# A change to a kernel

A Trainium2 kernel in raw Bass. Each change is traced through the code before it is run; then its result is given, and at the end why.

## The inputs

From the reference program:

~~~python
D_MODEL = 1024
BATCH = 1
SEQ = 1024
DEPTH = 1
HEAD_DIM = 64
GDN_HEADS = 6
GDN_DIM = GDN_HEADS * HEAD_DIM
GDN_CONV = 4
GDN_CHUNK = 64
NSA_HEADS = 6
NSA_KV_HEADS = 2
NSA_GROUP = NSA_HEADS // NSA_KV_HEADS
NSA_DIM = NSA_HEADS * HEAD_DIM
NSA_KV_DIM = NSA_KV_HEADS * HEAD_DIM
CMP_STRIDE = 16
CMP_LEN = 2 * CMP_STRIDE
SEL_BLOCK = 64
SEL_TOPK = 8
WINDOW = 512
Q_BLOCK = 128
CONV_CH = 256
CONV_WIDTH = 31
MIX_DIM = GDN_DIM + NSA_DIM + CONV_CH
D_FF = 2816
FFN_CONV = 3
ROPE_THETA = 10000.0
EPS = 1e-6
NEG = -1e30
FORCE = 1e4
SPLIT_SIZES = (GDN_DIM, GDN_DIM, GDN_DIM, GDN_DIM, GDN_HEADS, GDN_HEADS,
               NSA_DIM, NSA_KV_DIM, NSA_KV_DIM, NSA_KV_DIM, NSA_KV_DIM, NSA_KV_DIM, NSA_KV_DIM,
               3 * NSA_HEADS, 2 * CONV_CH)
IN_DIM = sum(SPLIT_SIZES)
kernel_name = "hybrid_gdn_nsa_conformer_block"
_drawn_inputs = setup_inputs
def setup_inputs(seed: int = 0) -> dict:
    key = jax.random.key(seed)
    ks = jax.random.split(key, 26)
    f32 = jnp.float32
    nrm = lambda k, shape, sc: jax.random.normal(k, shape, f32) * sc
    gain = lambda k, n: 1.0 + 0.05 * jax.random.normal(k, (DEPTH, n), f32)
    dt = jnp.exp(jax.random.uniform(ks[10], (DEPTH, GDN_HEADS), f32, math.log(1e-3), math.log(1e-1)))
    return {
        "x": jax.random.normal(ks[0], (BATCH, SEQ, D_MODEL), f32),
        "positions": (jnp.arange(SEQ, dtype=jnp.int32)[None, :]
                      + jax.random.randint(ks[1], (BATCH, 1), 0, SEQ, dtype=jnp.int32)),
        "norm_mix_pre": gain(ks[2], D_MODEL),
        "norm_mix_post": gain(ks[3], D_MODEL),
        "norm_ffn_pre": gain(ks[4], D_MODEL),
        "norm_ffn_post": gain(ks[5], D_MODEL),
        "w_in": nrm(ks[6], (DEPTH, D_MODEL, IN_DIM), D_MODEL ** -0.5),
        "w_out": nrm(ks[7], (DEPTH, MIX_DIM, D_MODEL), MIX_DIM ** -0.5),
        "gdn_conv_w": nrm(ks[8], (DEPTH, GDN_CONV, 3 * GDN_DIM), GDN_CONV ** -0.5),
        "gdn_a_log": jnp.log(jax.random.uniform(ks[9], (DEPTH, GDN_HEADS), f32, 1.0, 16.0)),
        "gdn_dt_bias": dt + jnp.log(-jnp.expm1(-dt)),
        "gdn_norm_g": gain(ks[11], HEAD_DIM),
        "nsa_cmp_wk": nrm(ks[12], (DEPTH, CMP_LEN, HEAD_DIM, HEAD_DIM), (CMP_LEN * HEAD_DIM) ** -0.5),
        "nsa_cmp_wv": nrm(ks[13], (DEPTH, CMP_LEN, HEAD_DIM, HEAD_DIM), (CMP_LEN * HEAD_DIM) ** -0.5),
        "nsa_cmp_pe_k": nrm(ks[14], (DEPTH, CMP_LEN, HEAD_DIM), 0.02),
        "nsa_cmp_pe_v": nrm(ks[15], (DEPTH, CMP_LEN, HEAD_DIM), 0.02),
        "cc_dw_w": nrm(ks[16], (DEPTH, CONV_WIDTH, CONV_CH), CONV_WIDTH ** -0.5),
        "cc_dw_b": nrm(ks[17], (DEPTH, CONV_CH), 0.02),
        "cc_ln_g": gain(ks[18], CONV_CH),
        "cc_ln_b": nrm(ks[19], (DEPTH, CONV_CH), 0.02),
        "ffn_w_up": nrm(ks[20], (DEPTH, D_MODEL, 2 * D_FF), D_MODEL ** -0.5),
        "ffn_conv_w": nrm(ks[21], (DEPTH, FFN_CONV, 2 * D_FF), FFN_CONV ** -0.5),
        "ffn_w_down": nrm(ks[22], (DEPTH, D_FF, D_MODEL), D_FF ** -0.5),
    }
def setup_inputs(seed=0):
    import zlib
    import numpy as np
    out = dict(_drawn_inputs(seed))
    spreads = {}
    factors = {'nsa_cmp_pe_k': 22.322, 'nsa_cmp_pe_v': 4.584, 'cc_dw_b': 3.027, 'cc_ln_b': 5.28}
    for name, (base, spread) in spreads.items():
        noise = np.random.default_rng([zlib.crc32(name.encode()), seed]).standard_normal(out[name].shape)
        drawn = base * np.exp(spread * noise) if base else spread * noise
        out[name] = __import__('jax').numpy.asarray(drawn.astype(out[name].dtype))
    for name, factor in factors.items():
        out[name] = (out[name] * factor).astype(out[name].dtype)
    return out
~~~

## The kernel

This version passes the check below. Parts that the changes do not touch are left out, as marked.

~~~python
import math
from contextlib import ExitStack
import numpy as np
import concourse.bass as bass
from concourse import mybir
F32 = mybir.dt.float32
BF16 = mybir.dt.bfloat16
I32 = mybir.dt.int32
F32R = mybir.dt.float32r
ACT = mybir.ActivationFunctionType
ALU = mybir.AluOpType
AX = mybir.AxisListType
P = 128
S = 1024
D = 1024
NT = S // P
KD = D // P
HD = 64
GH = 6
GDIM = GH * HD
CH = 64
NH = 6
KV = 2
GRP = NH // KV
# ... lines 25 to 34 left out
NF = DFF // P
# ... lines 36 to 62 left out
    def view(self, at, shape, dtype=F32):
        words = int(np.prod(shape)) // (2 if dtype == BF16 else 1)
        v = self.arena[:, at:at + words]
        if dtype != F32:
            v = v.bitcast(dtype)
        if len(shape) > 1:
            names = " ".join(f"d{i}" for i in range(len(shape)))
            v = v.rearrange(f"p ({names}) -> p {names}", **{f"d{i}": n for i, n in enumerate(shape)})
        return v
# ... lines 72 to 76 left out
class Count:
    def __init__(self, sem):
        self.sem, self.n = sem, 0
    def up(self, ins):
        ins.then_inc(self.sem, 1)
        self.n += 1
        return ins
    def settle(self, eng):
        eng.wait_ge(self.sem, self.n)
SPLIT_W = 1.0 / 64
def inv_freq():
    return (1.0 / (np.float32(THETA) ** (np.arange(0, HD, 2, dtype=np.float32) / np.float32(HD)))).astype(np.float32)
PC_GMIX, PC_GFFN, PC_GCONV, PC_CCW, PC_CCB, PC_LNG, PC_LNB, PC_GNG = 0, 8, 16, 52, 114, 116, 118, 120
# ... lines 90 to 107 left out
GROUPS = [(t, kind, kv) for t in range(NT) for kind in (1, 0) for kv in range(KV)]
# ... lines 109 to 112 left out
    for t, kind, kv in GROUPS:
# ... lines 114 to 124 left out
def ring(sizes, ends):
    at, places, after = 0, [], []
    for i, (n, r) in enumerate(sizes):
        for end in ends[:r + 1]:
            if at < end < at + n:
                at = end
        if at + n > ends[r]:
            at = 0
# ... lines 133 to 162 left out
)
_next = {name: iter(steps) for name, steps in THREADS.items()}
MIX = [next(_next[name]) for name in ORDER]
assert not any(list(left) for left in _next.values())
HT = NT // 2
LATE = {
    "n_ph": ("pcol_tp", 3),
    "n_cv": ("prow_zeroed", 1),
    "n_ou": ("pos_zeroed", 1),
    "qkv_st": ("prow_in", 224),
    "qk_in0": ("pos_in", 64),
    "kc_hi": ("rope_arg", 2),
    "kc_lo": ("pool_own", 4),
# ... lines 176 to 229 left out
def build(nc, a, out, scratch, qkv_mid):
    ctx = ExitStack()
    with ctx:
        sem_names = {}
        def sem(name):
            if name not in sem_names:
                sem_names[name] = ctx.enter_context(nc.semaphore(name))
            return sem_names[name]
        def late(name, value=0):
            early, base = LATE[name]
            return sem(early), base + value
        arena_at = -(-nc.sbuf_base // 32) * 32
        arena = ctx.enter_context(nc.sbuf_tensor("arena", [P, 53200], F32))
        R = Regions(arena)
# ... lines 244 to 246 left out
        def rounded(name, at, shape):
            return shaped(nc.alloc_sbuf_tensor_at(name, [P, math.prod(shape)], F32R, offset=arena_at + 4 * at), shape)
        def plain(name, at, shape):
            return shaped(nc.alloc_sbuf_tensor_at(name, [P, math.prod(shape)], F32, offset=arena_at + 4 * at), shape)
        psum = ctx.enter_context(nc.psum_tensor("psum", [P, 8, 512], F32))
# ... lines 252 to 280 left out
        qs = [rounded(f"qs{t}", q_tile(t), [NH, 2, HD]) for t in range(NT)]
        qsf = [plain(f"qsf{t}", q_tile(t), [NH, 2 * HD]) for t in range(NT)]
        ks_at = (49760, 27136)
        ks = [rounded(f"ks{s}", ks_at[s], [2 * KV, 2, HD]) for s in range(2)]
        ksf = [plain(f"ksf{s}", ks_at[s], [2 * KV, 2 * HD]) for s in range(2)]
        kT = rounded("kT", 32864, [2 * KV, S])
        v_p = rounded("v_p", 36960, [NT, 2, KV * HD])
        v_q = [rounded(f"v_q{kind}", w, [NT, KV * HD]) for kind, w in enumerate((39008, 28672))]
        qkt = [R.view(w, [9, P]) for w in (26624, 48224)]
        kcat = R.view(20480, [2, S])
        vcat = R.view(22528, [2, S])
        cacc = R.view(46176, [2, S])
        tmc = [R.view(48224 + 768 * s, [384]) for s in range(2)]
        tms = [R.view(48224 + 768 * s + 384, [384]) for s in range(2)]
# ... lines 295 to 297 left out
        at = [50272]
        def small(shape, dtype=F32):
            words = int(np.prod(shape))
            if dtype == BF16:
                words = (words + 1) // 2
            v = R.view(at[0], shape, dtype)
            at[0] += words
            assert at[0] <= 53200
            return v
# ... lines 307 to 309 left out
        EG = small([NT * GH])
        ED = small([NT * GH])
        EGL = small([NT, 2, 3])
# ... lines 313 to 318 stand in the diff
        pcol = small([3 * P])
        eps_c = small([1])
        eps_w = small([1])
        stat_a = small([NT * GH])
        stat_b = small([NT * GH])
        assert at[0] <= 53200 - 2 * HT * P
# ... lines 325 to 334 left out
        lnr = small([NT])
        ones_c = small([1])
        gng = small([1])
# ... lines 338 to 345 stand in the diff
        forced = small([4, NSLC])
        scored = small([4, NSLC])
        small([-at[0] % 8])
        kcs = rounded("kcs", at[0], [KV, CH])
        small([KV, CH])
# ... lines 351 to 357 left out
        selT = small([KV, P], BF16)
# ... lines 359 to 367 left out
        def mix2(shape, dtype=F32):
            w = int(np.prod(shape)) // (2 if dtype == BF16 else 1)
            v_ = R.view(m2[0], shape, dtype)
            m2[0] += w
            return v_
# ... lines 373 to 377 left out
        blk_of = mix1([S], BF16)
# ... lines 379 to 414 left out
        ck_rows = [slice(CH * kv, CH * kv + NCMP) for kv in range(KV)]
        kct = rounded("kct", 24576 + 2 * GDIM, [2, HD])
        kctf = plain("kctf", 24576 + 2 * GDIM, [2 * HD])
        kdec = [mix2([GH, HD]) for _ in range(2)]
        nwq = [mix2([3, 4, CH])]
        assert m2[0] <= 44128
        def mix2r(name, shape):
            mix2(shape)
            return rounded(name, m2[0] - math.prod(shape), shape)
        m2[0] = 27776
        qstk = [mix2r(f"qstk{kv}", [GRP, P]) for kv in range(KV)]
        assert m2[0] <= 28672
        m2[0] = 20480
        pt_p = [mix2r(f"pt_p{c}", [GDIM]) for c in range(2)]
        pt_q = [mix2r(f"pt_q{c}", [GDIM]) for c in range(2)]
        ot = mix2([GRP, P])
        assert m2[0] <= 22528
        m2[0] = 22528
        uu = [mix2([GH, HD]) for _ in range(2)]
        nwq.append(mix2([3, 4, CH]))
        QTc = [mix2([GH, CH])]
        assert m2[0] <= 24576
        m2[0] = 46176
        QTc.append(mix2([GH, CH]))
        csc = mix2([NH, CH])
        oacc = mix2([NH, HD])
        otmp = mix2([NH, HD])
        cmpg = mix2([NSLC, NSLC])
# ... lines 443 to 522 left out
        nsa_nt = [s for s in MIX if s[0] == "NT"]
# ... lines 524 to 527 left out
        def nt_at(step):
            if step in nsa_p3:
                return 3, sem("n_p3m"), sem("n_p3"), nsa_p3.index(step)
            return 6, sem("n_ptm"), sem("n_pt"), pt_use(step)
        def nt_turned(eng, step):
            _, turned, _, u = nt_at(step)
            eng.wait_ge(turned, u + 1)
        def probs(u):
            t, kind, _ = GROUPS[u // GRP]
            k0, k1 = key_blocks(t, kind)
# ... lines 538 to 541 left out
        for t, kind, _ in GROUPS:
            k0, k1 = key_blocks(t, kind)
# ... lines 544 to 548 left out
        LO, HI = slice(0, CH), slice(CH, P)
# ... lines 550 to 576 left out
        def mixer_constants(pool, own, part):
# ... lines 578 to 601 left out
            elif part == CONST_PARTS - 1:
                keep(causal, [[-1, P]], 0, 1, NEG)
                keep(far, [[1, P]], 0, -1, NEG, ALU.is_gt)
                keep(cmask, [[P, NT], [-STRIDE, CH]], -(CLEN - 1), 1, NEG)
                keep(blk_of, [[1, S]], 0, -SLC, 0.0)
                keep(blk_of, [[-1, S]], SLC - 1, SLC, 0.0)
                own.settle(pool)
                for i in range(4):
                    for half, rows in enumerate((LO, HI)):
                        cur = 2 * (4 + i) + half
                        for c0, c1, value in ((0, 1, FORCE), (cur - 1, cur + 1, FORCE), (cur + 1, NSLC, -1.0)):
                            if c0 < c1:
                                fill(forced[rows, i, c0:c1], value)
                                fill(scored[rows, i, c0:c1], 0.0)
                own.settle(pool)
                pool.memset(rank, 0.0).then_inc(sem("mix_consts"), 1)
            elif part in (1, 4):
                rows = LO if part == 1 else HI
                keep(maskD[rows], [[1, CH]], 0, -1, NEG)
                keep(Ic[rows], [[1, CH]], 0, -1, 1.0, ALU.not_equal)
# ... lines 622 to 642 left out
        def mixer_pool(pool):
            def I1():
# ... lines 645 to 649 left out
                pool.tensor_tensor(o[:, 0, :], c_[:, 0, :], s_[:, 1, :], ALU.subtract).then_inc(sem("kc_rot"), 1)
# ... lines 651 to 682 left out
            def Nc1(t):
# ... lines 684 to 687 left out
            def add(t, n):
                if n == 0:
                    pool.wait_ge(sem("n_ot"), t + 1)
                else:
                    pool.wait_ge(sem("n_pt"), pt_use(("Nb", t, 0)) + 1)
                pool.tensor_tensor(oacc, oacc, otmp, ALU.add).then_inc(sem("n_acc"), 1)
            def Nc3(t):
                add(t, 0)
            def Nb(t, kind):
# ... lines 697 to 714 left out
        def mixer_act(act):
            flat = lambda x: x.rearrange("p h d -> p (h d)")
# ... lines 717 to 728 left out
            def I3():
                act.wait_ge(sem("kcT_mm"), 1)
                act.activation(kcs.rearrange("p k c -> p (k c)"), psum[:, 2, 256:256 + KV * CH], ACT.Copy).then_inc(sem("kcT_out"), 1)
            def I4():
                act.wait_ge(sem("vc_mm"), 1)
                act.wait_ge(sem("kc_zero"), 2)
                for kv, rows in enumerate(ck_rows):
                    vc = psum[rows, 3, HD:2 * HD]
                    for p in range(kv, kv + 2):
                        act.activation(vcbd[rows, p, HD * kv:HD * kv + HD], vc, ACT.Copy).then_inc(sem("vc_out"), 1)
                    act.activation(cv[rows], vc, ACT.Copy).then_inc(sem("vc_out"), 1)
            def A1a(t):
                act.wait_ge(sem("g_qk"), t + 1)
                for i in range(2):
                    act.activation(flat(sq)[:, GDIM * i:GDIM * i + GDIM], psum[:, i, 0:GDIM], ACT.Square).then_inc(sem("g_sq"), 1)
            def A1s(t):
# ... lines 745 to 747 left out
                act.activation(rs, rs, ACT.Exp, scale=-0.5).then_inc(sem("g_rs"), 1)
            def A1b(t):
                act.wait_ge(sem("g_v"), t + 1)
                act.activation(flat(vt), psum[:, 0, 0:GDIM], ACT.Copy).then_inc(sem("g_vt"), 1)
            def A2a(t):
                act.wait_ge(sem("g_t1"), t + 1)
                act.activation(kTn, psum[:, 1, 0:GDIM].rearrange("p (h c) -> p h c", h=3), ACT.Copy).then_inc(sem("g_kT"), 1)
            def A2b(t):
                act.wait_ge(sem("g_t2"), 2 * t + 2)
                act.activation(flat(qT), psum[:, 1, 0:GDIM], ACT.Copy).then_inc(sem("g_qT"), 1)
            def A3a(t):
                act.wait_ge(sem("g_D"), t + 1)
                act.activation(flat(DTc), psum[:, 0, 0:GDIM], ACT.Exp).then_inc(sem("g_DT"), 1)
            def A4(t):
                act.wait_ge(sem("g_uwm"), 2 * t + 1)
                act.activation(flat(uu[t % 2]), psum[:, 0, 0:GDIM], ACT.Copy).then_inc(sem("g_uw"), 1)
                act.wait_ge(sem("g_uwm"), 2 * t + 2)
                act.activation(nwq[t % 2][:, :, 0:4:3], psum[:, 1, 0:GDIM].rearrange("p (h c d) -> p h c d", h=3, c=2), ACT.Copy, scale=-1.0).then_inc(sem("g_uw"), 1)
            def C1(t, c):
# ... lines 767 to 771 left out
                act.activation(flat(on)[rows], psum[rows, 2, 0:GDIM], ACT.Copy).then_inc(sem("c_oc"), 1)
                act.activation(flat(sq2)[rows], psum[rows, 2, 0:GDIM], ACT.Square).then_inc(sem("c_sq"), 1)
            def C1s(t):
                act.wait_ge(sem("c_ss"), t + 1)
                act.activation(rs2, ss2, ACT.Ln, bias=eps_c, scale=1.0 / HD).then_inc(sem("c_ln"), 1)
                act.wait_ge(sem("c_ln"), t + 1)
                act.activation(rs2, rs2, ACT.Exp, scale=-0.5).then_inc(sem("c_rs"), 1)
            def Nq(t, kv):
                act.wait_ge(sem("n_ptm"), pt_use(("Nq", t, kv)) + 1)
                act.activation(qstk[kv].rearrange("p g c -> p (g c)"), psum[:, 6, 0:GDIM], ACT.Copy).then_inc(sem("n_pt"), 1)
            def Nc1(t):
                act.wait_ge(sem("n_csc"), t + 1)
                act.activation(flat(csc), flat(csc), ACT.Exp).then_inc(sem("n_cex"), 1)
            def Nc2(t):
                u = pt_use(("Nc2", t))
                act.wait_ge(sem("n_ptm"), u + 1)
                act.activation(ptc.rearrange("p h c -> p (h c)"), psum[:, 6, 0:GDIM], ACT.Copy).then_inc(sem("n_pt"), 1)
            def Nidx(t):
                act.wait_ge(sem("n_ptm"), pt_use(("Nidx", t)) + 1)
                act.activation(selT[0:NSLC], psum[0:NSLC, 6, 0:2 * P].rearrange("p (k c) -> p k c", k=KV), ACT.Copy).then_inc(sem("n_pt"), 1)
            def Nx(t, kind, h):
                k0, k1 = key_blocks(t, kind)
                u = s_use(t, kind, h)
                n = (k1 - k0) * P
                act.wait_ge(sem("n_mx"), u + 1)
                if p_after[u] is not None:
                    t_, kind_, kv_ = GROUPS[p_after[u] // GRP]
                    nt_turned(act, ("NT", t_, kind_, kv_, key_blocks(t_, kind_)[1] - 1))
                act.activation(probs(u), s_psum(u, n), ACT.Exp,
                               bias=nmx[:, u % 2:u % 2 + 1], accum_out=psums[:, NH * kind + h:NH * kind + h + 1]).then_inc(sem("n_exp"), 1)
            def NT_(*of):
                x = nsa_nt.index(("NT",) + of)
                nt_turned(act, ("NT",) + of)
                act.activation(pt_p[x % 2], psum[:, nt_at(("NT",) + of)[0], 0:GDIM], ACT.Copy, scale=SPLIT_W).then_inc(late("n_ph")[0], 1)
            def Nu(t, kind, kv):
                rows = (LO, HI)[kv]
                act.wait_ge(sem("n_om"), GROUPS.index((t, kind, kv)) + 1)
                act.activation(flat(ot)[rows], psum[LO, 7, 0:GDIM], ACT.Copy).then_inc(late("n_ou")[0], 1)
            def No(t):
                act.wait_ge(sem("n_ptm"), pt_use(("No", t)) + 1)
                tok = slice(t * P, (t + 1) * P)
                act.activation(mix[:, 3:6, tok], psum[:, 6, 0:GDIM].rearrange("p (h c) -> p h c", h=3), ACT.Copy).then_inc(sem("n_pt"), 1)
            def WO(c):
                act.wait_ge(*late(f"wo_st{c % 2}", 16 * (c // 2 + 1)))
                if c == 2:
                    act.wait_ge(sem("n_sm"), 2 * NH * NT)
                if c == 3:
                    nt_turned(act, nsa_nt[-1])
# ... lines 820 to 824 left out
                act.activation(wo_p[c], wo_st[c % 2], ACT.Copy, scale=1.0 - SPLIT_W).then_inc(late("wo_hi")[0], 1)
# ... lines 826 to 833 left out
        def mixer_dve(v):
            flat = lambda x: x.rearrange("p h d -> p (h d)")
# ... lines 836 to 861 left out
            def A2b(t):
                v.wait_ge(sem("g_t2"), 2 * t + 2)
                v.tensor_copy(nwq[t % 2][:, :, 1:3].rearrange("p h c d -> p h (c d)"), psum[:, 0, 0:GDIM].rearrange("p (h c) -> p h c", h=3)).then_inc(sem("g_qgT"), 1)
            def A3a(t):
                v.wait_ge(sem("g_DTb"), t + 1)
                v.wait_ge(sem("g_kk"), t + 1)
                v.tensor_tensor(flat(LTc), psum[:, 1, 0:GDIM], flat(DTb), ALU.mult).then_inc(sem("g_LT"), 1)
            def A3b(t):
# ... lines 870 to 872 left out
                v.tensor_tensor(flat(QTc[t % 2]), psum[:, 0, 0:GDIM], flat(DTb), ALU.mult).then_inc(sem("g_QTc"), 1)
# ... lines 874 to 880 left out
            def X(t, l):
                v.wait_ge(sem("g_Xm"), 4 * t + l)
                v.wait_ge(sem("g_X"), 5 * t + l)
                v.tensor_tensor(flat(Xc), psum[:, 1, 0:GDIM], flat(Xc), ALU.add).then_inc(sem("g_X"), 1)
            def XT(t, l):
# ... lines 886 to 890 left out
                v.tensor_tensor(Tc, psum[:, 0, 0:GDIM].rearrange("p (h c) -> p h c", h=GH), Tc, ALU.add).then_inc(sem("g_Tc"), 1)
# ... lines 892 to 908 left out
            def C1n(t):
# ... lines 910 to 914 left out
            def C2(t):
# ... lines 916 to 918 left out
                for c in range(2):
                    tok = slice(t * P + c * CH, t * P + (c + 1) * CH)
                    v.scalar_tensor_tensor(out=mix[:, 0:3, tok], in0=psum[:, 2, 0:GDIM].rearrange("p (h c) -> p h c", h=3)[:, :, (HI, LO)[c]],
                                           scalar=gng, in1=zT[:, :, tok], op0=ALU.mult, op1=ALU.mult).then_inc(sem("c_m"), 1)
            gates = gate.rearrange("p t (h k) -> p t h k", k=3)
            heads = lambda ap: ap.rearrange("p (h d) -> p h d", h=NH)
            def Nc1(t):
                v.wait_ge(sem("n_cm"), t + 1)
                ps = heads(psum[:, 4, 0:GDIM])
# ... lines 928 to 932 left out
                v.tensor_tensor(csc, ps, bc(cmx, 2, CH), ALU.subtract).then_inc(sem("n_csc"), 1)
            def Nc1b(t):
# ... lines 935 to 938 left out
            def Nc3(t):
# ... lines 940 to 942 left out
                v.tensor_tensor(otmp, heads(psum[:, 7, 0:GDIM]), bc(gates[:, t, :, 0], 2, HD), ALU.mult).then_inc(sem("n_ot"), 1)
            def Nr(t, kv, part):
# ... lines 945 to 966 left out
            def Ns(t, kind, h):
                k0, k1 = key_blocks(t, kind)
# ... lines 969 to 973 left out
            def Nb(t, kind):
# ... lines 975 to 977 left out
                v.wait_ge(sem("n_ptm"), pt_use(("Nb", t, kind)) + 1)
                if kind and t:
                    v.wait_ge(sem("n_ptm"), pt_use(("No", t - 1)) + 1)
                elif kind == 0:
                    v.wait_ge(sem("n_acc"), 2 * t + 1)
                grouped = lambda ap: ap.rearrange("p (k g) d -> p k g d", k=KV)
                v.tensor_tensor(grouped(oacc if kind else otmp), psum[:, 6, 0:GDIM].rearrange("p (g k d) -> p k g d", g=GRP, k=KV),
                                grouped(bc(coef, 2, HD)), ALU.mult).then_inc(sem("n_pt"), 1)
            def NT_(*of):
                x = nsa_nt.index(("NT",) + of)
                bank, _, done, _ = nt_at(("NT",) + of)
                v.wait_ge(*late("n_ph", x + 1))
                v.scalar_tensor_tensor(out=pt_q[x % 2], in0=pt_p[x % 2], scalar=1.0 - 1.0 / SPLIT_W, in1=psum[:, bank, 0:GDIM],
                                       op0=ALU.mult, op1=ALU.add).then_inc(done, 1)
            def WO(c):
                if c in WO_DVE:
                    v.wait_ge(*late("wo_hi", c + 1))
                    v.tensor_tensor(wo_q[c], wo_st[c % 2], wo_p[c], ALU.subtract).then_inc(late("wo_lv")[0], 1)
            def WM(t):
                mix_split_lo(v, t)
            run(dict(WO=WO, WM=WM, I1=I1, I2=I2, C2=C2, A1r=A1r, A1n=A1n, A2b=A2b, A3a=A3a, A3b=A3b, M=M, X=X, XT=XT, B1=B1, B2=B2, C1r=C1r,
                     C1n=C1n, Nc1=Nc1, Nc1b=Nc1b, Nc3=Nc3, Nr=Nr, Ns=Ns, NT=NT_, Nb=Nb))
        def mixer_pe(pe):
            def I0():
                pe.wait_ge(sem("graw"), 1)
                pe.wait_ge(sem("mix_consts"), 1)
                pe.wait_ge(sem("cat_out"), 4)
                for i, m in enumerate((Ucum, SL, half_ones[0], half_ones[1])):
                    ins = pe.matmul(psum[:, 2, 64 * i:64 * i + 48], m, graw, start=True, stop=True)
                ins.then_inc(sem("gp_cum"), 1)
            def compress(cat, w, col, load, done):
                pe.wait_ge(sem(load), 32)
                for l in range(CLEN):
                    for rows, out_rows in zip((LO, HI), ck_rows):
# ... lines 1012 to 1014 left out
                ins.then_inc(sem(done), 1)
# ... lines 1016 to 1018 left out
            def I2():
                pe.wait_ge(*late("kc_lo", 1))
                pe.wait_ge(sem("gp_exp"), 6)
                pe.transpose(psum[:, 2, 256:256 + KV * CH], kctf, ident).then_inc(sem("kcT_mm"), 1)
# ... lines 1023 to 1029 left out
            flat = lambda x: x.rearrange("p h d -> p (h d)")
# ... lines 1031 to 1066 left out
            def per_chunk(out, lhs, rhs, start=True):
                for h in range(GH):
                    for rows in (LO, HI):
                        ins = pe.matmul(out[rows, h * CH:(h + 1) * CH], lhs[rows, h], rhs[rows, h], start=start, stop=True,
                                        skip_group_check=True)
                return ins
            def A3a(t):
# ... lines 1074 to 1077 left out
                pe.matmul(o, SL, Drhs, start=False, stop=True, skip_group_check=True).then_inc(sem("g_D"), 1)
# ... lines 1079 to 1133 left out
            def B3(t, c):
# ... lines 1135 to 1137 left out
                for h in range(GH):
                    ins = pe.matmul(psum[O_AT[c], 2, h * CH:(h + 1) * CH], QTc[t % 2][rows, h], vn[rows, h], start=False, stop=True,
                                    skip_group_check=True)
# ... lines 1141 to 1157 left out
            def Nc1(t):
# ... lines 1159 to 1165 left out
                for h in range(NH):
                    ins = pe.matmul(o[:, h], qstk[h // GRP][:, h % GRP], kcs[:, h // GRP], start=False, stop=True, skip_group_check=True)
                ins.then_inc(sem("n_cm"), 1)
            def Nc2(t):
                pt_free(("Nc2", t))
                pe.wait_ge(sem("n_pc0"), 1) if t == 0 else pe.wait_ge(sem("n_pcn"), t + 1)
                for p in range(3):
                    ins = pe.transpose(psum[:, 6, p * P:(p + 1) * P], csc.rearrange("p h c -> p (h c)")[:, p * P:(p + 1) * P], ident)
                ins.then_inc(sem("n_ptm"), 1)
            def Nc3(t):
                u = pt_use(("Nc2", t))
                pe.wait_ge(sem("n_pt"), u + 1)
                if t == 0:
                    pe.wait_ge(sem("vcbd_in"), 32)
                pe.wait_ge(*late("n_ou", 4 * t + 2))
                for p in range(3):
                    ins = pe.matmul(psum[:, 7, p * P:(p + 1) * P], ptc[:, p], vcbd[:, p], start=True, stop=True)
                ins.then_inc(late("n_cv")[0], 1)
            def Nidx(t):
                pt_free(("Nidx", t))
                pe.wait_ge(sem("n_sel"), 2 * (t - 3))
                for kv in range(KV):
                    ins = pe.transpose(psum[0:NSLC, 6, kv * P:(kv + 1) * P], selb[:, kv], ident)
                ins.then_inc(sem("n_ptm"), 1)
            def Ns(t, kind, h):
                k0, k1 = key_blocks(t, kind)
# ... lines 1192 to 1195 left out
                elif s_before(u) is not None:
# ... lines 1197 to 1199 left out
                for c0 in range(k0, k1, 4):
                    c1 = min(c0 + 4, k1)
                    bank = s_banks[u][(c0 - k0) // 4]
                    o = psum[:, bank, 0:(c1 - c0) * P]
# ... lines 1204 to 1217 stand in the diff
                bank, turned, done, n = nt_at(step)
                if step == nsa_p3[0]:
                    pe.wait_ge(sem("kc_mul"), 4)
                    pe.wait_ge(sem("vc_out"), 6)
                if n:
                    pe.wait_ge(done, n)
                u = s_use(t, kind, GRP * kv)
                pe.wait_ge(sem("n_exp"), u + GRP)
                k0, _ = key_blocks(t, kind)
                for g in range(GRP):
                    ins = pe.transpose(psum[:, bank, g * P:(g + 1) * P], probs(u + g)[:, (b - k0) * P:(b - k0 + 1) * P], ident)
                ins.then_inc(turned, 1)
            def NV(t, kind, kv, b):
                _, _, done, u = nt_at(("NT", t, kind, kv, b))
                pe.wait_ge(done, u + 1)
                x = nsa_nt.index(("NT", t, kind, kv, b))
                n = GROUPS.index((t, kind, kv))
                k0, k1 = key_blocks(t, kind)
                if b == k0:
                    if (kind, kv) == (0, 0):
                        pe.wait_ge(sem("n_ot"), t + 1)
                    elif n:
                        pe.wait_ge(*late("n_ou", n))
                own_v = slice(HD * kv, HD * (kv + 1))
                for w, p in ((v_p[:, b, kind], pt_p[x % 2]), (v_q[kind][:, b], pt_q[x % 2])):
                    ins = pe.matmul(psum[LO, 7, 0:GDIM], w[:, own_v], p, start=b == k0 and p is pt_p[x % 2], stop=True, skip_group_check=True)
                if b == k1 - 1:
                    ins.then_inc(sem("n_om"), 1)
            def Nb(t, kind):
                pt_free(("Nb", t, kind))
                pe.wait_ge(*late("n_ou", GROUPS.index((t, kind, 1)) + 1))
                for g in range(GRP):
                    ins = pe.transpose(psum[:, 6, g * P:(g + 1) * P], ot[:, g], ident)
                ins.then_inc(sem("n_ptm"), 1)
            def No(t):
                pt_free(("No", t))
                pe.wait_ge(sem("n_acc"), 2 * t + 2)
                for p in range(3):
                    ins = pe.transpose(psum[:, 6, p * P:(p + 1) * P], flat(oacc)[:, p * P:(p + 1) * P], ident)
# ... lines 1257 to 1263 left out
        def mix_split_hi(act, t):
# ... lines 1265 to 1269 left out
            act.activation(mix_p[mixp_of(t)], mix[:, :, t * P:(t + 1) * P], ACT.Copy, scale=SPLIT_W).then_inc(sem("mx_hi"), 1)
        def mix_split_lo(v, t):
            v.wait_ge(sem("mx_hi"), t + 1)
            tok = slice(t * P, (t + 1) * P)
# ... lines 1274 to 1320 left out
        def wout_act(act):
            def W1(t):
# ... lines 1323 to 1326 left out
                act.activation(wrs[:, t:t + 1], wss[:, t:t + 1], ACT.Ln, bias=eps_w, scale=1.0 / D).then_inc(late("w_ln")[0], 1)
                act.wait_ge(*late("w_ln", t + 1))
                act.activation(wrs[:, t:t + 1], wrs[:, t:t + 1], ACT.Exp, scale=-0.5).then_inc(late("w_rs")[0], 1)
            def WN(t):
# ... lines 1331 to 1333 left out
                act.activation(wrs[:, NT + t:NT + t + 1], wss[:, NT + t:NT + t + 1], ACT.Ln, bias=eps_c, scale=1.0 / D).then_inc(late("v_ln")[0], 1)
# ... lines 1335 to 1467 left out
        def up_dve(v):
            for u in range(NU):
                j, g = divmod(u, 2)
                ps, y = up_ps[j % 2][:, g], up_y(u)
# ... lines 1472 to 1605 left out
        def down_pe(pe):
            def pair(kk, t, first, last):
                s = kk % 4
                tok = slice((t % HT) * P, (t % HT + 1) * P)
# ... lines 1610 to 1619 left out
            for m in range(2):
                k0 = NF * m
# ... lines 1622 to 1646 left out
        def piece_load(sp, n):
            kind, c = PIECES[n]
            st, _ = piece(n)
# ... lines 1650 to 1705 left out
        def h_lo(v, t):
            v.wait_ge(sem("h_hi"), t + 1)
            tok = slice(t * P, (t + 1) * P)
# ... lines 1709 to 1739 left out
        def tm_bank(*step):
            return psum[:, TM_STEPS.index(step) % 4, :]
# ... lines 1742 to 1756 left out
        def _(sp):
# ... lines 1758 to 1800 left out
        def _(pool):
# ... lines 1802 to 1821 left out
            for t in range(NT):
# ... lines 1823 to 1829 left out
                pool.tensor_tensor(o[:, :, :, 0, :], vc[:, :, :, 0, :], vs[:, :, :, 1, :], ALU.subtract).then_inc(sem("rot"), 1)
# ... lines 1831 to 1833 left out
            for t in range(NT):
# ... lines 1835 to 1841 left out
                pool.tensor_tensor(o[:, :, :, 0, :], vc[:, :, :, 0, :], vs[:, :, :, 1, :], ALU.subtract).then_inc(sem("rot"), 1)
# ... lines 1843 to 1855 left out
        def _(act):
# ... lines 1857 to 1859 left out
            for t in range(NT):
# ... lines 1861 to 1863 left out
                act.activation(rms[:, t:t + 1], ssq[:, t:t + 1], ACT.Ln, bias=eps_c, scale=1.0 / D).then_inc(sem("ssq"), 1)
                act.wait_ge(sem("ssq"), 2 * t + 2)
                act.activation(rstd[:, t:t + 1], rms[:, t:t + 1], ACT.Exp, scale=-0.5).then_inc(sem("rms"), 1)
# ... lines 1867 to 1876 left out
            for i in range(U_KC):
                ps = cm_ps[i % 2]
                act.wait_ge(sem("cm_done"), i + 1)
                if i < U_CONV:
                    if i % 2 == 0:
                        act.activation(cacc[:, i // 2], ps, ACT.Copy, scale=1.0 / SPLIT_W).then_inc(sem("cu_out"), 1)
                    else:
                        act.activation(glu[i // 2], ps, ACT.Tanh, scale=0.5 / SPLIT_W).then_inc(sem("cu_out"), 1)
                elif i < U_Z:
# ... lines 1886 to 1889 left out
                    act.activation(y_qkv[c % 3], ps, ACT.Copy,
                                   scale=pcol[:, PC_GCONV + 27 + c:PC_GCONV + 28 + c]).then_inc(sem("tap0"), 1)
                else:
                    act.activation(zT[:, i - U_Z], ps, ACT.Silu, scale=1.0 / SPLIT_W).then_inc(sem("z_out"), 1)
                for n in AFTER_CM.get(i, ()):
                    split_hi(act, n)
                if U_CONV < i <= U_Z:
                    silu(act, i - U_CONV - 1)
                if i == U_Z + 1:
                    qkv_store(act, 8)
            for t in range(NT):
                act.wait_ge(sem("tm_done"), t + 1)
                act.activation(v_p[:, t], tm_bank("KV", t).rearrange("p (w c) -> p w c", w=4)[:, 1:4:2, :], ACT.Copy,
                               scale=(1.0 / SPLIT_W - 1.0) / SPLIT_W).then_inc(sem("tm_act"), 1)
                if t >= 1:
                    k_hi(act, t - 1)
                if t >= 2:
                    kt_copy(act, t - 2)
                for n in AFTER_KV.get(t, ()):
                    split_hi(act, n)
            for t in range(NT):
                act.wait_ge(sem("tm_done"), NT + t + 1)
                ps = tm_bank("Q", t)
                act.activation(ab[:, t], ps[:, NH * HD:NH * HD + 2 * GH], ACT.Copy, scale=1.0 / SPLIT_W).then_inc(sem("ab_out"), 1)
                act.activation(gate[:, t], ps[:, NH * HD + 2 * GH:QCOLS], ACT.Copy, scale=1.0 / SPLIT_W).then_inc(sem("tm_act"), 1)
# ... lines 1915 to 1926 left out
            act.activation(stat_a, stat_b, ACT.Exp, scale=-1.0).then_inc(sem("gp_e"), 1)
# ... lines 1928 to 1930 left out
            act.activation(stat_c, ab[:, :, GH:], ACT.Exp, scale=-1.0).then_inc(sem("gp_e"), 1)
            act.activation(gate, gate, ACT.Exp, scale=-1.0).then_inc(sem("gp_e"), 1)
# ... lines 1933 to 1942 left out
        def _(v):
            own = Count(sem("dve_own"))
            def rope_tables():
# ... lines 1946 to 1955 left out
                c1 = 6.28125
# ... lines 1957 to 1967 left out
            for t in range(NT):
# ... lines 1969 to 1977 left out
                if t == NT // 2:
                    v.wait_ge(sem("pcol_tp"), 3)
# ... lines 1980 to 2004 left out
            for i in range(U_KC):
# ... lines 2006 to 2009 left out
                elif U_CONV <= i < U_Z:
                    c = i - U_CONV
                    y, ps = y_qkv[c % 3], cm_ps[i % 2]
# ... lines 2013 to 2022 left out
                if i == 2:
# ... lines 2024 to 2026 left out
                    own.settle(v)
                if i:
                    taps(TAPS[i])
            for n in range(2 * NT):
                b, t = divmod(n, NT)
                s = t % 2
                ps = tm_bank(("KV", "Q")[b], t)
                v.wait_ge(sem("tm_act"), n + 1)
                if n >= 2:
                    v.wait_ge(sem("rot"), 2 * (n - 1) + (2 if n == NT else 0))
                if n == NT + 1:
                    v.wait_ge(sem("k_lo"), NT)
                if b == 0:
                    for kind in range(2):
                        own.up(v.scalar_tensor_tensor(out=v_q[kind][:, t], in0=ps[:, P * (2 * kind + 1):P * (2 * kind + 2)],
                                                      scalar=1.0 / SPLIT_W ** 2, in1=v_p[:, t, kind], op0=ALU.mult, op1=ALU.subtract))
                for tab, dst in ((cos_t, (kmc, tmc)[b]), (sin_t, (kms, tms)[b])):
                    if b == 0:
                        ins = v.tensor_tensor(dst[s].rearrange("p (w c d) -> p w c d", w=2, d=32),
                                              ps.rearrange("p (w c d) -> p w c d", w=4, d=32)[:, 0:4:2],
                                              bc(bc(tab[:, t], 1, 4), 1, 2), ALU.mult)
                    else:
                        ins = v.scalar_tensor_tensor(out=dst[s].rearrange("p (c d) -> p c d", d=32),
                                                     in0=ps[:, 0:384].rearrange("p (c d) -> p c d", d=32),
                                                     scalar=HD ** -0.5 / SPLIT_W, in1=bc(tab[:, t], 1, 12), op0=ALU.mult, op1=ALU.mult)
                    if tab is cos_t:
                        own.up(ins)
# ... lines 2054 to 2091 left out
        def _(pe):
            def unit(i, blocks=((0, 512), (512, 1024))):
                kind, c = ("cm", i) if i < U_KC else (("kc", "vc")[i - U_KC], 1)
                p, q = cm_w[c % 3] if i < U_KC else (kc_w, vc_w)[i - U_KC]
                pe.wait_ge(sem("w_lo"), PIECES.index((kind, c)) + 1)
# ... lines 2097 to 2111 left out
            for t in range(NT):
                if t == NT // 2:
                    pe.wait_ge(sem("prow_in"), 16 * 14)
                    for j in range(3):
                        pe.transpose(psum[:, 2, j * P:(j + 1) * P], prow[:, j, :], ident).then_inc(sem("pcol_tp"), 1)
# ... lines 2117 to 2132 left out
            for n, (name, t) in enumerate(TM_STEPS):
# ... lines 2134 to 2139 left out
                tok = slice(t * P, (t + 1) * P)
# ... lines 2141 to 2176 left out
~~~

## The check

Each version is built for the chip and then run in the instruction-level simulator with its race detector on. The run must end, and the outputs must be finite and agree with the reference within bounds. A version can fail by a data race, a semaphore race, a deadlock, NaN or inf, wrong values, a read of memory that it has not written, or a refusal by the build. The simulator fills memory that was never written with NaN and refuses most reads of bytes that still belong to an earlier tile.

## Change 1, to the kernel above

~~~diff
--- before.py
+++ after.py
@@ -313,6 +313,7 @@
         graw = small([NT * GH])
         beta = small([NT * GH])
         assert at[0] >= 51200
+        ident_r = rounded("ident_r", at[0], [P])
         ident = small([P])
         identb = small([P], BF16)
         prow = R.view(43104, [3, P])
@@ -338,8 +339,9 @@
         dtb = small([GH])
         alog = small([GH])
         maskD = small([CH], BF16)
-        causal = small([P], BF16)
-        far = small([P], BF16)
+        small([-at[0] % 8])
+        causal_r, causal = rounded("causal_r", at[0], [P]), small([P])
+        far_r, far = rounded("far_r", at[0], [P]), small([P])
         stat_c = small([NT, GH])
         Ic = small([CH])
         tri = small([NSLC, NSLC], BF16)
@@ -1204,14 +1206,15 @@
                     last = c1 == k1
                     sel = kind == 0 and t >= 4
                     far_c = kind == 1 and t >= WINDOW // P and c0 == k0
-                    ins = pe.matmul(o, qstk[kv][:, g], kT[:, KV * kind + kv, c0 * P:c1 * P], start=True, stop=True, skip_group_check=True)
                     cs = min(c1, t)
-                    if sel and cs > c0:
-                        pe.matmul(o[:, 0:(cs - c0) * P], selT[:, kv], blk_of[:, c0 * P:cs * P], start=False, stop=True, skip_group_check=True)
+                    masked = sel and cs > c0
+                    if masked:
+                        pe.matmul(o[:, 0:(cs - c0) * P], selT[:, kv], blk_of[:, c0 * P:cs * P], start=True, stop=True, skip_group_check=True)
+                    ins = pe.matmul(o, qstk[kv][:, g], kT[:, KV * kind + kv, c0 * P:c1 * P], start=not masked, stop=True, skip_group_check=True)
                     if far_c:
-                        ins = pe.matmul(o[:, 0:P], identb, far, start=False, stop=True, skip_group_check=True)
+                        ins = pe.matmul(o[:, 0:P], ident_r, far_r, start=False, stop=True, skip_group_check=True)
                     if last:
-                        ins = pe.matmul(o[:, (c1 - c0 - 1) * P:], identb, causal, start=False, stop=True, skip_group_check=True)
+                        ins = pe.matmul(o[:, (c1 - c0 - 1) * P:], ident_r, causal_r, start=False, stop=True, skip_group_check=True)
                 ins.then_inc(sem("n_sm"), 1)
             def NT_(t, kind, kv, b):
                 step = ("NT", t, kind, kv, b)
~~~

### Trace

1. The hunks in order.
 - Hunk 1: a second handle `ident_r` (F32R, 128 words) is laid at the offset that `ident = small([P])` takes next. `at[0]` does not advance.
 - Hunk 2: `causal` and `far` go from BF16 (64 words each) to F32 (128 words each), after a pad to a multiple of 8 words. F32R handles `causal_r` and `far_r` lie on the same words.
 - Hunk 3: in PE `Ns`, the block-selection matmul (`selT`, `blk_of`) moves ahead of the score matmul and takes `start=True`. The score matmul takes `start=not masked`. The two mask matmuls read `ident_r` with `far_r` or `causal_r`. No semaphore line changes. The banks are those of `s_banks[u]`.

2. Does `ident_r` name the bytes of `ident`? `rounded` allocates at `arena_at + 4 * at`, and `R.view` slices `self.arena[:, at:at + words]`. The next `small` call is `ident`, at the same `at[0]`, so both cover the same 512 bytes per partition. No pad precedes it. The printed sizes EG, ED, EGL, graw and beta are 48 words each, and the start 50272 is a multiple of 8. The smalls in between are left out, so 32-byte alignment cannot be totalled. The element alignment that the Trainium skill's SBUF page asks for is 4 bytes for fp32, and any word offset meets that.

3. Do `causal_r` and `far_r` match their plain twins? In `rounded("causal_r", at[0], [P]), small([P])` the tuple is evaluated left to right: the handle takes `at[0]`, then `small` takes the same offset and advances 128. `far_r` then starts 128 words later, where `far` starts. There is no off-by-one-slot error.

4. Space. Growth is 64 + 64 words plus at most 7 of pad, 540 bytes at most, and the later `small([-at[0] % 8])` can shift by up to 7 words. The assertion `at[0] <= 53200 - 2 * HT * P` comes before `causal`, and hunk 1 allocates nothing, so its value is unchanged. The later smalls are held by `assert at[0] <= 53200`. Several declarations are left out, so the total cannot be formed. It stays a residual risk, as does the shift of later constants within the top 1024 words.

5. Who writes the mask bytes before PE reads them? Pool runs `keep(causal, ...)` and `keep(far, ...)`, then `own.settle(pool)`, the fills of `forced` and `scored`, another `own.settle(pool)`, and `pool.memset(rank, 0.0).then_inc(sem("mix_consts"), 1)`. PE's `I0` does `pe.wait_ge(sem("mix_consts"), 1)`. The settle makes the writes complete before the increment, so the wait covers `causal` and `far` in their new dtype. The initial fill lies in left-out parts, but it names the same views. `ident` is read as fp32 by PE long before, in the `pcol_tp` transposes, and it is not rewritten in any printed line.

6. Is it a fault that the F32R names are never destinations? The opposite alias is in use: `kctf` and `qsf` are plain names over rounded bytes, and `pe.transpose(..., kctf, ident)` reads a name with its own allocation. That shows byte-level aliasing between handles, though not F32 written and F32R read. In every printed case an F32R matmul operand is written through its F32R handle (`kcs`, `qstk`, `pt_p`, `v_p`). So a builder rule about the producer's dtype could bite here. The Trainium skill does not say that such a rule exists, and no printed line states one. This remains the main uncertainty of the build, not an established refusal.

7. Operand legality. Both operands of each changed matmul are now F32R: stationary `ident_r` [128, 128], moving `causal_r` or `far_r` [128, 128], output 128 fp32 columns in one bank. Dtypes match within the instruction. `selT` with `blk_of` stays BF16 on both sides. Different dtypes already met in one accumulation chain before (F32R scores, BF16 masks), and PSUM holds fp32. Hence no operand-pair mismatch arises.

8. Values of the masks. Identity entries are 0 and 1. Mask entries are 0 or NEG = -1e30. A reduced-precision read of -1e30 still leaves about -1e30, which is finite, and 0 × -1e30 is zero. BF16 had already rounded NEG. After subtracting the maximum, the exponential gives 0 either way.

9. The reordered chain, by hand, with `kind == 0`.
 - t = 0: `sel` is false and `masked` is false. The score matmul has `start=True`, then causal accumulates, in the old order.
 - t = 4, blocks 0..4: chunk c0 = 0, c1 = 4, cs = 4. The mask matmul writes columns 0..511 with `start=True`, and the score matmul adds on all 512. Chunk c0 = 4, c1 = 5, cs = 4: `cs > c0` is false, so the score matmul starts the bank and causal adds at column 0.
 - t = 5, second chunk c0 = 4, c1 = 6, cs = 5: the mask matmul writes columns 0..127 and the score matmul covers 0..255 with `start=False`.
 - t = 7, second chunk c0 = 4, c1 = 8, cs = 7: the mask covers 0..383 and the score 0..511.

10. Do columns 128..255 at t = 5 pick up stale scores? They were not written by the starting matmul. The Trainium skill's PSUM page says that `first_mm` clears the written-bits of the whole 2 KiB bank on the quadrants written, and that a later matmul without it overwrites where the bit is clear. The output spans 128 partitions, so all four quadrants are cleared. Columns 128..255 are overwritten by the score, columns 0..127 receive mask plus score, and the causal matmul at `(c1 - c0 - 1) * P` = 128 adds onto bits that the score matmul set. At t = 7 the last 128 columns do the same. The suspicion fails on the bank-wide clear.

11. Does another open group share the bank? `o = psum[:, bank, 0:...]` starts at column 0, and the former score matmul also had `start=True` at the same point in the chain. The bank is cleared once per chunk in both versions, so no other group meets a new clear.

12. Rounding of the new order: 0 + s equals s, and -1e30 + s equals -1e30 in fp32, in either order.

13. Waits and the signal. The moved read of `selT` sits after the waits at the head of `Ns`. Part of those are left out, but no wait stood between the old score matmul and the old mask matmul. `ins.then_inc(sem("n_sm"), 1)` follows the loop. The final chunk always has `last` true, so `ins` is the causal matmul as before, and the count stays one per `Ns`. MATMULs complete in program order on PE, so the one increment covers all chunks.

14. The far mask: `far_c` needs `kind == 1`, and `masked` needs `kind == 0`. They never coincide. For t = 4, c0 = k0, the score matmul starts, then `far_r` adds on columns 0..127.

15. Weighing. The most suspect new access is the score matmul with `start=False` over columns that the mask did not write. It is closed by the bank-wide clear of `start=True` on the `selT` matmul. The F32R reads of bytes written as F32 and the unseen space total are residual build risks. No race, lost increment or wrong value follows from the printed lines. The forecast is a pass, with a build refusal as the likeliest alternative.

Verdict before the run: it passes the check (chance of passing: 66 in 100).

### Result

The version read memory that it had not written, or went out of bounds.

~~~text
RuntimeError: Attempt to read data for sbuf tensor ident_r_105 (id: 63) accessed memory that's potentially conflicting with
  - arena (line 242, 
~~~

## Trying a fix

The simulator refuses a read under `ident_r_105` (id 63). Its bytes potentially conflict with the arena allocated at line 242, `arena = ctx.enter_context(...)`; the message is cut after "line 242,". Hunk 1 gives `ident_r` its own allocation at the `at[0]` that `ident = small([P])` then takes. No printed line writes under `ident_r`; `ident` is an arena view. The mask matmul in `Ns` reads it, so identical bytes do not make an identical tensor. `causal_r` and `far_r` repeat the slip: `keep` writes only `causal` and `far`. A repair must read each operand under its writing name. Copies under the F32R names would need a signal, and `ident` must stay readable for the transposes. The arena F32 views need neither, and avoid relying on an F32R bitcast of F32-produced data.

~~~diff
--- before.py
+++ after.py
@@ -314,5 +314,4 @@
         beta = small([NT * GH])
         assert at[0] >= 51200
-        ident_r = rounded("ident_r", at[0], [P])
         ident = small([P])
         identb = small([P], BF16)
@@ -340,7 +339,6 @@
         alog = small([GH])
         maskD = small([CH], BF16)
-        small([-at[0] % 8])
-        causal_r, causal = rounded("causal_r", at[0], [P]), small([P])
-        far_r, far = rounded("far_r", at[0], [P]), small([P])
+        causal = small([P])
+        far = small([P])
         stat_c = small([NT, GH])
         Ic = small([CH])
@@ -1213,7 +1211,7 @@
                     ins = pe.matmul(o, qstk[kv][:, g], kT[:, KV * kind + kv, c0 * P:c1 * P], start=not masked, stop=True, skip_group_check=True)
                     if far_c:
-                        ins = pe.matmul(o[:, 0:P], ident_r, far_r, start=False, stop=True, skip_group_check=True)
+                        ins = pe.matmul(o[:, 0:P], ident, far, start=False, stop=True, skip_group_check=True)
                     if last:
-                        ins = pe.matmul(o[:, (c1 - c0 - 1) * P:], ident_r, causal_r, start=False, stop=True, skip_group_check=True)
+                        ins = pe.matmul(o[:, (c1 - c0 - 1) * P:], ident, causal, start=False, stop=True, skip_group_check=True)
                 ins.then_inc(sem("n_sm"), 1)
             def NT_(t, kind, kv, b):
~~~

All three mask operands are now read through the arena that holds their writes, so the refused access is gone. The F32 masks and the reordered chain stay; only the F32R reading is given up. Plain F32 matmuls such as `SL, Drhs` already run. No semaphore count changes, and space shrinks by at most the removed pad. The remaining risk is a fault hidden behind this stop, chiefly in the score matmul that now accumulates after `selT`. Chance of passing: 86 in 100.

The patched version passed the check.

The run confirms that reading `ident`, `causal` and `far` under their arena names ends the refusal, and that the reordered chain passes; it was not run on a chip. It cures the fault but gives up the F32R reading; no run tested the removed pad alone. The message names `ident_r` alone, so that `causal_r` and `far_r` would be refused too is inferred. The lines that make `SL` and `Drhs` are left out, so the printed code does not show that their matmul is plain F32. "Would need a signal" overlooks that Pool's copies could precede `mix_consts`.

## Why change 1 failed

The rule comes from the check's statement: most reads under one name of bytes that still belong to another are refused. Before the change, `identb`, `far` and `causal` were arena views and were read as such; the printed `keep` lines write `far` and `causal` under those names, so owner and reader agreed. The write of `identb` is left out.

No version was run on a chip. A chip has no tensor names; the mask bytes are ordered by `mix_consts`, and 0, 1 and about -1e30 survive rounding. So likely only the checker objects.

The trace in hindsight. Step 6 went wrong. It noted that "in every printed case an F32R matmul operand is written through its F32R handle", then treated the departure as a possible builder rule and left it as "not an established refusal". The check's own text already says that the simulator refuses most reads of bytes that still belong to an earlier tile.

Its example of `kctf` and `qsf` does show two names over the same bytes, but no printed line shows which name wrote them, so it does not show that cross-name reads are allowed.

Step 5 asked who writes the bytes but answered for `causal`, `far` and `ident`, not for the names PE reads; the `mix_consts` wait orders the writes and does not change their owner. Step 15 then ranked the risk as a build refusal, the wrong kind. Step 9's block ranges rest on `key_blocks`, which is not printed; the column numbers in step 10 rest on them too, but the bank-wide clear does not, and the patched version keeps that order and passed.

To carry over. When a change adds a second separately allocated name over bytes that another tensor owns, look for a write under the new name before its first read; a semaphore that orders the old name's writes does not satisfy this simulator's ownership check.
